# The order in which the sync queue loads the expert weights: down-projection loads trail the gate/up loads by one block, across the routing and expert phases

A Trainium2 kernel in raw Bass, reviewed for correctness before it was run.

## The reference

~~~python
import jax, jax.numpy as jnp
from jax import lax
import numpy as np
D_MODEL = 1024
BATCH = 1
SEQ = 512
DEPTH = 1
CHUNK = 64
CONV_WIDTH = 512
CONV_KERNEL = 31
RWKV_WIDTH = 512
RWKV_HEAD = 64
RWKV_HEADS = RWKV_WIDTH // RWKV_HEAD
LORA_W = 64
LORA_A = 64
LORA_G = 128
N_EXPERTS = 64
TOP_K = 8
N_GROUPS = 8
TOPK_GROUPS = 4
D_EXPERT = 256
D_SHARED = 256
ROUTED_SCALE = 2.5
EXPERT_BLOCK = 256
RMS_EPS = 1e-6
LN_EPS = 1e-5
GN_EPS = 64e-5
COL_CONV = 2 * CONV_WIDTH
COL_RWKV = 3 * RWKV_WIDTH + LORA_W + LORA_A + LORA_G
COL_GATE = 2 * D_MODEL
D_IN = COL_CONV + COL_RWKV + COL_GATE
kernel_name = 'hybrid_conv_rwkv7_moe_stream_encoder'
def rmsnorm(x, g):
    x32 = x.astype(jnp.float32)
    y = x32 * lax.rsqrt(jnp.mean(x32 * x32, axis=-1, keepdims=True) + RMS_EPS)
    return (y * g.astype(jnp.float32)).astype(x.dtype)
def layernorm(x, g, b):
    x32 = x.astype(jnp.float32)
    mu = jnp.mean(x32, axis=-1, keepdims=True)
    var = jnp.mean(jnp.square(x32 - mu), axis=-1, keepdims=True)
    y = (x32 - mu) * lax.rsqrt(var + LN_EPS) * g.astype(jnp.float32) + b.astype(jnp.float32)
    return y.astype(x.dtype)
def conformer_conv(zc, conv_w, conv_b, ln_g, ln_b, p_conv):
    u = zc[..., :CONV_WIDTH] * jax.nn.sigmoid(zc[..., CONV_WIDTH:])
    u = lax.conv_general_dilated(
        u, conv_w[:, None, :], window_strides=(1,),
        padding=[(CONV_KERNEL - 1, 0)],
        dimension_numbers=('NWC', 'WIO', 'NWC'),
        feature_group_count=CONV_WIDTH) + conv_b
    u = jax.nn.silu(layernorm(u, ln_g, ln_b))
    return u @ p_conv
def rwkv7_time_mix(zr, mu, w0, w2, a0, a2, g2, k_k, k_a, r_k, gn_g, gn_b, p_rwkv):
    B, S, _ = zr.shape
    f32 = jnp.float32
    prev = jnp.pad(zr, ((0, 0), (1, 0), (0, 0)))[:, :S]
    zr = zr + (prev - zr) * mu
    RW = RWKV_WIDTH
    r, k, v, wd, ad, gd = jnp.split(
        zr, [RW, 2 * RW, 3 * RW, 3 * RW + LORA_W, 3 * RW + LORA_W + LORA_A], axis=-1)
    w = -jax.nn.softplus(-(w0 + jnp.tanh(wd) @ w2)) - 0.5
    decay = jnp.exp(-jnp.exp(w.astype(f32)))
    a = jax.nn.sigmoid(a0 + ad @ a2)
    g = jax.nn.sigmoid(gd) @ g2
    kk = k * k_k
    k = k * (1.0 + (a - 1.0) * k_a)
    def heads(t):
        return t.astype(f32).reshape(B, S, RWKV_HEADS, RWKV_HEAD)
    r, k, v, kk, a, decay = (heads(t) for t in (r, k, v, kk, a, decay))
    kk = kk * lax.rsqrt(jnp.maximum(jnp.sum(kk * kk, axis=-1, keepdims=True), 1e-24))
    def step(state, inp):
        r_t, w_t, k_t, v_t, kk_t, a_t = inp
        sa = jnp.einsum('bhvk,bhk->bhv', state, -kk_t)
        state = (state * w_t[:, :, None, :]
                 + sa[..., None] * (kk_t * a_t)[:, :, None, :]
                 + v_t[..., None] * k_t[:, :, None, :])
        y_t = jnp.einsum('bhvk,bhk->bhv', state, r_t)
        return state, y_t
    xs = tuple(jnp.moveaxis(t, 1, 0) for t in (r, decay, k, v, kk, a))
    state0 = jnp.zeros((B, RWKV_HEADS, RWKV_HEAD, RWKV_HEAD), f32)
    _, y = lax.scan(step, state0, xs)
    y = jnp.moveaxis(y, 0, 1)
    mu_y = jnp.mean(y, axis=-1, keepdims=True)
    var_y = jnp.mean(jnp.square(y - mu_y), axis=-1, keepdims=True)
    y = ((y - mu_y) * lax.rsqrt(var_y + GN_EPS)).reshape(B, S, RW)
    y = y * gn_g.astype(f32) + gn_b.astype(f32)
    y = y + (jnp.sum(r * k * r_k.astype(f32), axis=-1, keepdims=True) * v).reshape(B, S, RW)
    return (y.astype(zr.dtype) * g) @ p_rwkv
def mixing_sublayer(h, w_in, mu_shift, conv_w, conv_b, conv_ln_g, conv_ln_b, p_conv,
                    w0, w2, a0, a2, g2, k_k, k_a, r_k, gn_g, gn_b, p_rwkv, w_o):
    z = h @ w_in
    zc, zr, zg = jnp.split(z, [COL_CONV, COL_CONV + COL_RWKV], axis=-1)
    y_conv = conformer_conv(zc, conv_w, conv_b, conv_ln_g, conv_ln_b, p_conv)
    y_rwkv = rwkv7_time_mix(zr, mu_shift, w0, w2, a0, a2, g2, k_k, k_a, r_k, gn_g, gn_b, p_rwkv)
    g_conv, g_rwkv = jnp.split(jax.nn.sigmoid(zg), 2, axis=-1)
    return (g_conv * y_conv + g_rwkv * y_rwkv) @ w_o
def moe_ffn(h, w_router, b_router, we_gate, we_up, we_down, ws_gate, ws_up, ws_down):
    B, S, D = h.shape
    t = h.reshape(-1, D)
    n = t.shape[0]
    f32 = jnp.float32
    per_grp = N_EXPERTS // N_GROUPS
    scores = jax.nn.sigmoid((t @ w_router).astype(f32))
    biased = scores + b_router.astype(f32)
    grp_score = lax.top_k(biased.reshape(n, N_GROUPS, per_grp), 2)[0].sum(-1)
    _, top_grp = lax.top_k(grp_score, TOPK_GROUPS)
    grp_mask = jnp.any(top_grp[:, :, None] == jnp.arange(N_GROUPS), axis=1)
    masked = jnp.where(jnp.repeat(grp_mask, per_grp, axis=1), biased, -jnp.inf)
    _, idx = lax.top_k(masked, TOP_K)
    sel = jnp.take_along_axis(scores, idx, axis=1)
    gate = sel / jnp.sum(sel, axis=-1, keepdims=True) * ROUTED_SCALE
    n_assign = n * TOP_K
    flat_e = idx.reshape(-1)
    order = jnp.argsort(flat_e)
    e_sorted = flat_e[order]
    tok = order // TOP_K
    counts = jnp.bincount(flat_e, length=N_EXPERTS)
    padded = (counts + EXPERT_BLOCK - 1) // EXPERT_BLOCK * EXPERT_BLOCK
    pad_end = jnp.cumsum(padded)
    pad_start = pad_end - padded
    start = jnp.cumsum(counts) - counts
    dest = pad_start[e_sorted] + jnp.arange(n_assign) - start[e_sorted]
    n_blocks = -(-n_assign // EXPERT_BLOCK) + N_EXPERTS
    buf = jnp.zeros((n_blocks * EXPERT_BLOCK, D), t.dtype).at[dest].set(t[tok])
    blk_expert = jnp.minimum(
        jnp.searchsorted(pad_end, jnp.arange(n_blocks) * EXPERT_BLOCK, side='right'),
        N_EXPERTS - 1)
    def expert_block(args):
        xb, e = args
        return (jax.nn.silu(xb @ we_gate[e]) * (xb @ we_up[e])) @ we_down[e]
    yb = lax.map(expert_block, (buf.reshape(n_blocks, EXPERT_BLOCK, D), blk_expert))
    y = yb.reshape(-1, D)[dest] * gate.reshape(-1)[order][:, None].astype(t.dtype)
    routed = jax.ops.segment_sum(y, tok, num_segments=n)
    shared = (jax.nn.silu(t @ ws_gate) * (t @ ws_up)) @ ws_down
    return (routed + shared).reshape(B, S, D)
def setup_inputs(seed: int = 0) -> dict:
    key = jax.random.key(seed)
    keys = jax.random.split(key, 40)
    counter = [0]
    def nk():
        k = keys[counter[0]]
        counter[0] += 1
        return k
    def nrm(shape, scale):
        return jax.random.normal(nk(), shape, jnp.float32) * scale
    def gain(shape):
        return 1.0 + nrm(shape, 0.05)
    L, D, CW, RW = DEPTH, D_MODEL, CONV_WIDTH, RWKV_WIDTH
    return {
        'x': nrm((BATCH, SEQ, D), 1.0),
        'c': nrm((BATCH, D), 1.0),
        'w_ada': nrm((L, D, 6 * D), 0.5 * D ** -0.5),
        'b_ada': nrm((L, 6 * D), 0.02),
        'norm_mix_pre': gain((L, D)),
        'norm_mix_post': gain((L, D)),
        'norm_ffn_pre': gain((L, D)),
        'norm_ffn_post': gain((L, D)),
        'w_in': nrm((L, D, D_IN), D ** -0.5),
        'mu_shift': jax.random.uniform(nk(), (L, COL_RWKV), jnp.float32),
        'conv_w': nrm((L, CONV_KERNEL, CW), CONV_KERNEL ** -0.5),
        'conv_b': nrm((L, CW), 0.02),
        'conv_ln_g': gain((L, CW)),
        'conv_ln_b': nrm((L, CW), 0.02),
        'p_conv': nrm((L, CW, D), CW ** -0.5),
        'w0': nrm((L, RW), 1.0) - 1.5,
        'w2': nrm((L, LORA_W, RW), LORA_W ** -0.5),
        'a0': nrm((L, RW), 0.5),
        'a2': nrm((L, LORA_A, RW), 0.5 * LORA_A ** -0.5),
        'g2': nrm((L, LORA_G, RW), LORA_G ** -0.5),
        'k_k': 0.85 + nrm((L, RW), 0.05),
        'k_a': gain((L, RW)),
        'r_k': nrm((L, RWKV_HEADS, RWKV_HEAD), 0.1),
        'gn_g': gain((L, RW)),
        'gn_b': nrm((L, RW), 0.02),
        'p_rwkv': nrm((L, RW, D), RW ** -0.5),
        'w_o': nrm((L, D, D), D ** -0.5),
        'w_router': nrm((L, D, N_EXPERTS), D ** -0.5),
        'b_router': nrm((L, N_EXPERTS), 0.01),
        'we_gate': nrm((L, N_EXPERTS, D, D_EXPERT), D ** -0.5),
        'we_up': nrm((L, N_EXPERTS, D, D_EXPERT), D ** -0.5),
        'we_down': nrm((L, N_EXPERTS, D_EXPERT, D), D_EXPERT ** -0.5),
        'ws_gate': nrm((L, D, D_SHARED), D ** -0.5),
        'ws_up': nrm((L, D, D_SHARED), D ** -0.5),
        'ws_down': nrm((L, D_SHARED, D), D_SHARED ** -0.5),
    }
def reference(x, c, w_ada, b_ada, norm_mix_pre, norm_mix_post, norm_ffn_pre, norm_ffn_post,
              w_in, mu_shift, conv_w, conv_b, conv_ln_g, conv_ln_b, p_conv,
              w0, w2, a0, a2, g2, k_k, k_a, r_k, gn_g, gn_b, p_rwkv, w_o,
              w_router, b_router, we_gate, we_up, we_down, ws_gate, ws_up, ws_down):
    for l in range(DEPTH):
        mod = jax.nn.silu(c) @ w_ada[l] + b_ada[l]
        sh1, sc1, gt1, sh2, sc2, gt2 = (m[:, None, :] for m in jnp.split(mod, 6, axis=-1))
        h = rmsnorm(x, norm_mix_pre[l]) * (1.0 + sc1) + sh1
        y = mixing_sublayer(h, w_in[l], mu_shift[l], conv_w[l], conv_b[l], conv_ln_g[l],
                            conv_ln_b[l], p_conv[l], w0[l], w2[l], a0[l], a2[l], g2[l],
                            k_k[l], k_a[l], r_k[l], gn_g[l], gn_b[l], p_rwkv[l], w_o[l])
        x = x + gt1 * rmsnorm(y, norm_mix_post[l])
        h = rmsnorm(x, norm_ffn_pre[l]) * (1.0 + sc2) + sh2
        y = moe_ffn(h, w_router[l], b_router[l], we_gate[l], we_up[l], we_down[l],
                    ws_gate[l], ws_up[l], ws_down[l])
        x = x + gt2 * rmsnorm(y, norm_ffn_post[l])
    return x
_drawn_inputs = setup_inputs
def setup_inputs(seed=0):
    import zlib
    import numpy as np
    out = dict(_drawn_inputs(seed))
    spreads = {}
    factors = {'norm_ffn_post': 4.123, 'conv_b': 2.874, 'conv_ln_b': 3.646, 'k_k': 3.247, 'gn_b': 5.184}
    for name, (base, spread) in spreads.items():
        noise = np.random.default_rng([zlib.crc32(name.encode()), seed]).standard_normal(out[name].shape)
        drawn = base * np.exp(spread * noise) if base else spread * noise
        out[name] = __import__('jax').numpy.asarray(drawn.astype(out[name].dtype))
    for name, factor in factors.items():
        out[name] = (out[name] * factor).astype(out[name].dtype)
    return out
~~~

## The kernel before

This version passed the check below.

Parts that the change does not touch are left out, as marked.

~~~python
from contextlib import ExitStack
import concourse.bass as bass
from concourse import mybir
F32 = mybir.dt.float32
F32R = mybir.dt.float32r
BF16 = mybir.dt.bfloat16
I32 = mybir.dt.int32
U32 = mybir.dt.uint32
ALU = mybir.AluOpType
ACT = mybir.ActivationFunctionType
AX = mybir.AxisListType
P = 128
D = 1024
S = 512
KD = D // P
NT = S // P
CW = 512
CK = 31
RW = 512
RT_ = RW // P
HEADS, HD = 8, 64
LORA_W, LORA_A, LORA_G = 64, 64, 128
COL_CONV = 2 * CW
COL_RWKV = 3 * RW + LORA_W + LORA_A + LORA_G
COL_GATE = 2 * D
NE, NG, PER, TOPK, TOPG = 64, 8, 8, 8, 4
DE = 256
SCALE = 2.5
RMS_EPS, LN_EPS, GN_EPS = 1e-6, 1e-5, 64e-5
DECAY = float(0.6065306597126334)
N = 512
# ... lines 32 to 43 left out
class Memory:
    def __init__(self, nc, stack):
        self.nc, self.stack, self.semaphores = nc, stack, []
    def sb(self, name, shape, dtype=F32):
        return self.stack.enter_context(self.nc.sbuf_tensor(name, shape, dtype))
    def bank(self, name, shape=None):
        return self.stack.enter_context(self.nc.psum_tensor(name, shape or [P, N], F32))
    def sem(self, name):
        self.semaphores.append(self.nc.alloc_semaphore(name=name))
# ... lines 53 to 56 left out
VEC_ROWS = [("mu_shift", COL_RWKV // P), ("conv_b", 4), ("conv_ln_g", 4), ("conv_ln_b", 4), ("w0", 4),
            ("a0", 4), ("k_k", 4), ("k_a", 4), ("r_k", 4), ("gn_g", 4), ("gn_b", 4)]
VEC_AT = {}
# ... lines 60 to 63 left out
N_VEC = _row
N_TAP = CK * (CW // P)
GAINS = ["norm_mix_pre", "norm_mix_post", "norm_ffn_pre", "norm_ffn_post"]
ADA = 6 * D // N
N_WIDE = ADA + 2 * len(GAINS)
IN_SLICES = ([(o, N) for o in range(0, COL_CONV, N)]
# ... lines 70 to 72 left out
STREAM = [("ada", i) for i in range(4)]
_ada = 4
for _i in range(len(IN_SLICES)):
    STREAM.append(("in", _i))
    if _i >= 1 and _ada < ADA:
        STREAM.append(("ada", _ada))
        _ada += 1
# ... lines 80 to 82 left out
STREAM_AT = {item: n for n, item in enumerate(STREAM)}
RING1 = 3
PAIR = 2 * P
FIRST = 4
DIRECT = 2
Z_TILES = [(s, t) for s, (_, w) in enumerate(IN_SLICES) for t in range(w // P)]
NZ_RWKV, NZ_CONV, NZ_GATE = COL_RWKV // P, COL_CONV // P, COL_GATE // P
Z_KINDS = ([("value", i) for i in range(NZ_CONV // 2)] + [("sigmoid", i) for i in range(NZ_CONV // 2)]
           + [("rwkv", i) for i in range(3 * RW // P)] + [("gate", i) for i in range(NZ_GATE)]
           + [("rwkv", i) for i in range(3 * RW // P, NZ_RWKV)])
TAPS_A_TILE = 6
TAPS = CK * (CW // P)
def mod_part(keep, i):
    return keep.mod[:, i * N:i * N + N] if i < ADA - 2 else keep.gate2[:, (i - ADA + 2) * N:(i - ADA + 3) * N]
def project(nc, w, keep, mix):
    with ExitStack() as stack:
        m = Memory(nc, stack)
        with ExitStack() as first_use:
            mf = Memory(nc, first_use)
            ring = mf.sb("ring1", [P, RING1, KD, N])
# ... lines 103 to 200 left out
        def _(act):
# ... lines 202 to 241 left out
            for n, (s, t) in enumerate(Z_TILES):
# ... lines 243 to 254 left out
                else:
                    if i == NZ_GATE - 2:
                        act.wait_ge(s_glu, RT_)
                    act.activation(mix.gates[:, i, :], z[:, :], ACT.Sigmoid).then_inc(s_zA, 1)
                if n % 2 and n // 2 + 2 < len(Z_TILES) // 2:
                    split(n // 2 + 2)
                if t == 3 and 1 <= s <= ADA - 4:
                    gain_copy(s + 3)
        @block.tensor
        def _(pe):
# ... lines 265 to 323 left out
            for n, (s, t) in enumerate(Z_TILES):
# ... lines 325 to 334 left out
                for k in range(KD):
                    if n == 0:
                        pe.wait_ge(s_hhi, k + 1)
                        pe.wait_ge(s_hlo, k + 1)
                    for i, (weights, h) in enumerate(((w_hi[:, n // 2 % 2, k, cs], h_hi), (w_hi[:, n // 2 % 2, k, cs], h_lo),
                                                      (w_lo[:, k, cs], h_hi))):
                        last = pe.matmul(pz[n % 3][:, :], weights, h[:, k, :],
                                         start=(k == 0 and i == 0), stop=(k == KD - 1 and i == 2))
                last.then_inc(s_z, 1)
                if t == 3 and 1 <= s <= ADA - 4:
                    gain_row(s + 3)
                    ada_direct(s + 3)
                    ada_sum(s + 3)
        @block.vector
        def _(dve):
# ... lines 350 to 416 left out
            for n, (s, t) in enumerate(Z_TILES):
# ... lines 418 to 422 left out
                elif kind == "sigmoid":
                    nc.vector.tensor_tensor(upad[:, i, CK - 1:], upad[:, i, CK - 1:], glu[:, i % 2, :],
                                            ALU.mult).then_inc(s_glu, 1)
                if t == 0 and 1 <= s <= ADA - 4:
                    ada_partial(s + 3)
                elif t == 3 and 1 <= s <= ADA - 4:
                    mod_row(s + 3)
                if n + 1 == NZ_CONV:
                    dve.wait_ge(s_const, 5)
                    dve.wait_ge(s_glu, RT_)
                elif n + 1 > NZ_CONV and t:
                    conv_taps(made, min(TAPS, made + TAPS_A_TILE))
                    made = min(TAPS, made + TAPS_A_TILE)
            assert made == TAPS
def rwkv(nc, w, keep, mix):
    with ExitStack() as stack:
        m = Memory(nc, stack)
        T4 = [P, RT_, S]
        PER_C = [P, NT, HEADS, P]
        A, aB = m.sb("A_T", T4), m.sb("aB", T4)
        XS, XTS = m.sb("X", PER_C), m.sb("XT", PER_C)
        ABT, ABR = m.sb("AB_before", PER_C), m.sb("AB_upto", PER_C)
# ... lines 445 to 458 left out
        B = 32
        L32, X32 = m.sb("L32", [P, B, B]), m.sb("X32", [P, B, B])
        rank1 = m.sb("rank1", [P, 256])
        Z = L32[:, :, :].rearrange("p a b -> p (a b)").rearrange("p (h t) -> p h t", h=HEADS)
        x32_flat = X32[:, :, :].rearrange("p a b -> p (a b)")
        G = x32_flat[:, 0:RW]
# ... lines 465 to 468 left out
        AKR = spill[:, 2048:3072].rearrange("p (h t) -> p h t", h=HEADS)
        K_tok = spill[:, 3072:3584]
        AKT = mix.zr[:, 12:14, :].rearrange("p a s -> p (a s)").rearrange("p (h t) -> p h t", h=HEADS)
        KV = keep.mod[:, 0:3 * RT_ * HD].rearrange("p (c r v) -> p c r v", c=3, r=RT_)
# ... lines 473 to 518 left out
        LAST_C = NT - 1
        KINDS = 3
        mix.spilled = nc.dram_tensor("gate_columns", (P, NZ_GATE // 2, S), F32, kind="Internal").ap()
# ... lines 522 to 730 left out
        def _(pe):
            pe.wait_ge(s_w, 48)
            pe.wait_ge(s_act, 2)
            for j, (weights, inputs) in enumerate(((loras[0:LORA_W, :], zr[0:LORA_W, 12, :]), (loras[LORA_W:P, :], zr[LORA_W:P, 12, :]),
                                                   (g2[:, :], zr[:, 13, :]))):
                for r in range(RT_):
                    if j:
                        pe.wait_ge(s_loraA, RT_ * (j - 1) + r + 1)
                    pe.matmul(bank(r), weights[:, r * P:(r + 1) * P], inputs, start=True, stop=True).then_inc(s_lora, 1)
                if j == 0:
                    pe.wait_ge(s_io, 10)
# ... lines 742 to 759 left out
            for r in range(RT_):
                pe.wait_ge(s_aop, r + 1)
                pe.wait_ge(s_bop, r + 1)
                for c in range(NT):
                    for q in range(2):
                        mm = operand((r, q), aB, A, c, tiles(2 * c + q)[:, r, :])
                    if r == RT_ - 1:
                        mm.then_inc(s_T, 1)
            def turn(source, dst, c):
                for r in range(RT_):
                    mm = pe.transpose(tiles(dst)[:, r, :], source[:, r, span(c)], keep.ident[:, :])
                return mm
            def turn_k(c):
                if c:
                    pe.wait_ge(s_KVA, 2 * c)
                turn(k_, 2, c).then_inc(s_K, 1)
            def turn_v(c):
                if c == LAST_C:
                    pe.wait_ge(s_UV, 1)
                elif c:
                    pe.wait_ge(s_BA, c)
                turn(v_, 3, c).then_inc(s_V, 1)
            def turn_b(c):
                pe.wait_ge(s_Bs, c + 1)
                pe.wait_ge(s_Y0A, c + 1)
                turn(aB, 3, c).then_inc(s_B, 1)
            def pairs(c, kind):
                lhs, rhs = ((k_, A), (k_, r_), (aB, r_))[kind]
# ... lines 788 to 876 left out
            def y(c):
# ... lines 878 to 881 left out
                for r in range(RT_):
                    if c:
                        pe.matmul(tiles(3)[:, r, :], Mbd[:, r, :], r_[:, r, span(c)], start=True, stop=False)
                    for q in range(2):
                        mm = pe.matmul(tiles(3)[:, r, :], Upad[:, 2 * r + q, :], ABR[:, c, RT_ * q + r, :],
                                       start=(c == 0 and q == 0), stop=(q == 1))
                mm.then_inc(s_Y, 1)
            pe.wait_ge(s_TA, NT)
# ... lines 890 to 950 left out
        def _(dve):
            link = Link(dve, s_v)
            V = nc.vector
# ... lines 954 to 1021 left out
            def mask(c, kind):
                dve.wait_ge(s_pair, KINDS * c + kind + 1)
                if kind == 0 and c:
                    dve.wait_ge(s_G0, c)
                elif kind == 1 and c:
                    dve.wait_ge(s_Y0, c)
                elif kind == 1:
# ... lines 1029 to 1033 left out
            for j in range(B - 1):
# ... lines 1035 to 1041 left out
                else:
                    added.then_inc(s_sub, 1)
                if 4 <= j and (j - 4) % 4 == 0 and (j - 4) // 4 < 2 * KINDS:
                    mask((j - 4) // 4 // KINDS, (j - 4) // 4 % KINDS)
                if j < B - 2:
# ... lines 1047 to 1137 left out
def merge(nc, w, keep, mix):
    with ExitStack() as stack:
# ... lines 1140 to 1158 left out
        s_root = m.sem("p3_inverse_root")
        s_y = m.sem("p3_rwkv_out")
        s_p = m.sem("p3_projected")
        s_pV = m.sem("p3_projected_taken")
# ... lines 1163 to 1202 left out
        def _(act):
# ... lines 1204 to 1214 left out
            for t in range(NT):
                act.wait_ge(s_o, 2 * t + 2)
                for half in range(2):
                    act.wait_ge(s_y, RT_)
                    if t or half:
                        link.wait()
# ... lines 1221 to 1235 left out
        def _(pe):
# ... lines 1237 to 1239 left out
            def square_sums():
                for r in range(RT_):
                    pe.wait_ge(s_sq, r + 1)
                    pe.matmul(bank[r][:, :], headones[:, :], sq[:, r, :], start=True, stop=True).then_inc(s_var, 1)
            for j, (p_w, src, s_in, s_ready) in enumerate(((p_conv, co, s_pc, None), (p_rwkv, y, s_pr, s_y))):
                pe.wait_ge(s_in, 16)
                if s_ready:
# ... lines 1247 to 1269 left out
        def _(dve):
            link = Link(dve, s_v)
            V = nc.vector
# ... lines 1273 to 1292 left out
            for r in range(RT_):
# ... lines 1294 to 1297 left out
                link(V.tensor_tensor(y[:, r, :], y[:, r, :], mix.bonus[:, r, :], ALU.add))
                V.tensor_tensor(y[:, r, :], y[:, r, :], mix.gate_r[:, r, :], ALU.mult).then_inc(s_y, 1)
                if r < 3:
                    gate_product(3 + r)
# ... lines 1302 to 1314 left out
                dve.wait_ge(s_x1, t + 1)
                link(V.scalar_tensor_tensor(out=h2(t), in0=x[:, t, :], scalar=rstd[:, 1, t:t + 1], in1=g2row,
                                            op0=ALU.mult, op1=ALU.mult))
                V.tensor_tensor(h2(t), h2(t), shift, ALU.add).then_inc(s_h2, 1)
MAXB = NE + S * TOPK // P - 1
NO_TOKEN, NO_ROW = 8 * S, 16 * S * TOPK
BIG = 1e30
def route(nc, w, keep, moe):
    with ExitStack() as stack:
        m = Memory(nc, stack)
        scratch = m.sb("scratch4", [P, 5 * D])
        spare = [0]
        def old(*shape):
            size = 1
            for n in shape:
                size *= n
            spare[0] += size
            assert spare[0] <= 5 * D
            flat = scratch[:, spare[0] - size:spare[0]]
            names = "abc"[:len(shape)]
            if len(shape) == 1:
                return flat
            return flat.rearrange("p (%s) -> p %s" % (" ".join(names), " ".join(names)), **dict(zip(names, shape)))
        h2 = moe.xg
        h2T = m.sb("h2T", [P, KD, S])
        br = m.sb("b_router", [P, NE])
        ws = m.sb("ws", [P, 2, KD, DE])
        sig, gu = m.sb("sig4", [P, 2, DE]), m.sb("gu4", [P, 2, DE])
        hT = m.sb("hT4", [P, 2, 2, P])
        E = [P, NT, NE]
        wsd, wr, g8 = old(2, D), old(KD, NE), old(NT, NG, 8)
        scores, biased, sel, gated, left, rank, resets = (old(NT, NE) for _ in range(7))
        gs, top4, top8 = (m.sb(n, [P, NT, 8]) for n in ("gs", "top4", "top8"))
        gleft = m.sb("gleft", [P, NT, NG])
        gmask = m.sb("gmask", [P, NT, NG])
        total, over = m.sb("total", [P, NT]), m.sb("over", [P, NT])
        toki, tokf, pi, pf = m.sb("toki", [P, NT], I32), m.sb("tokf", [P, 3, NT]), m.sb("pi", [P, 1], I32), m.sb("pf", [P, 1])
        iota_i = m.sb("iota_i", [P, S], I32)
        values = m.sb("table_values", [P, NT * NE, 3])
        colf, before = m.sb("colf4", [P, P]), m.sb("before", [P, P])
        cnt, more, ends, done_, part = (old(NE) for _ in range(5))
        bf = m.sb("bf", [P, 4])
        bank = [m.bank(f"d{i}") for i in range(8)]
        s_h, s_wr, s_ws = [m.sem(f"p4_h2_{t}_in") for t in range(NT)], m.sem("p4_router_in"), m.sem("p4_shared_in")
        s_io = m.sem("p4_iotas")
        s_t, s_tA, s_tV = m.sem("p4_h2_turned"), m.sem("p4_h2T_by_scalar"), m.sem("p4_h2T_by_vector")
        s_lg, s_sc = m.sem("p4_logits"), m.sem("p4_scores")
        s_sel, s_tri = m.sem("p4_selected"), m.sem("p4_before_mask")
        s_pos, s_blk, s_blkp = m.sem("p4_places"), m.sem("p4_blocks"), m.sem("p4_blocks_turned")
        s_s, s_sA, s_sV = m.sem("p4_shared_up"), m.sem("p4_shared_sigmoid"), m.sem("p4_shared_hidden")
        s_ht, s_htA = m.sem("p4_hidden_turned"), m.sem("p4_hiddenT")
        s_dn, s_dnA = m.sem("p4_shared_down"), m.sem("p4_shared_out")
        s_v = m.sem("p4_vector_chain")
        block = stack.enter_context(nc.Block())
        @block.sync
        def _(sp):
            for t in range(NT):
                sp.dma_start(h2[:, t, :], keep.h2_dram[t * P:(t + 1) * P, :]).then_inc(s_h[t], 16)
            sp.dma_start(wr[:, :, :], w["w_router"][0].rearrange("(k p) n -> p k n", p=P)).then_inc(s_wr, 16)
            sp.dma_start(br[:, :], w["b_router"][0].rearrange("(a n) -> a n", a=1).to_broadcast([P, NE])).then_inc(s_wr, 16)
            for j, name in enumerate(("ws_gate", "ws_up")):
                sp.dma_start(ws[:, j, :, :], w[name][0].rearrange("(k p) n -> p k n", p=P)).then_inc(s_ws, 16)
            sp.dma_start(wsd[:, :, :], w["ws_down"][0].rearrange("(k p) n -> p k n", p=P)).then_inc(s_ws, 16)
            for b in range(moe.RING):
                moe.load_gate_up(sp, b, b)
                moe.load_down(sp, b, b)
        @block.gpsimd
        def _(pool):
            pool.iota(toki[:, :], [[P, NT]], base=0, channel_multiplier=1).then_inc(s_io, 1)
            pool.iota(pi[:, :], [[0, 1]], base=0, channel_multiplier=1).then_inc(s_io, 1)
            pool.iota(iota_i[:, :], [[1, S]], base=0, channel_multiplier=0).then_inc(s_io, 1)
            pool.memset(resets[:, :, :], 1.0).then_inc(s_io, 1)
            pool.memset(moe.offsets[:, 0:1], float(NO_TOKEN)).then_inc(s_io, 1)
            pool.memset(moe.offsets[:, 1:2], float(NO_ROW)).then_inc(s_io, 1)
            pool.wait_ge(s_io, 6)
            pool.memset(resets[:, :, 0:1], 0.0).then_inc(s_io, 1)
        @block.scalar
        def _(act):
            for t in range(NT):
                act.wait_ge(s_t, 2 * t + 1)
                act.activation(h2T[:, 0:4, t * P:(t + 1) * P], bank[0][:, :].rearrange("p (k s) -> p k s", k=4),
                               ACT.Copy).then_inc(s_tA, 1)
            act.wait_ge(s_lg, 1)
            act.activation(scores[:, :, :], bank[2][:, 0:NT * NE].rearrange("p (t e) -> p t e", t=NT),
                           ACT.Sigmoid).then_inc(s_sc, 1)
            def sigmoid(t):
                act.wait_ge(s_s, t + 1)
                if t >= 2:
                    act.wait_ge(s_sV, t - 1)
                act.activation(sig[:, t % 2, :], bank[4 + t % 2][:, 0:DE], ACT.Sigmoid).then_inc(s_sA, 1)
            sigmoid(0)
            for t in range(NT):
                if t < NT - 1:
                    sigmoid(t + 1)
                act.wait_ge(s_ht, t + 1)
                if t >= 2:
                    act.wait_ge(s_dn, t - 1)
                act.activation(hT[:, t % 2, :, :], bank[3][:, 0:2 * P].rearrange("p (k s) -> p k s", k=2),
                               ACT.Copy).then_inc(s_htA, 1)
                act.wait_ge(s_dn, t + 1)
                for half in range(2):
                    act.activation(moe.shared[:, t, half * N:half * N + N], bank[6 + half][:, :], ACT.Copy).then_inc(s_dnA, 1)
        @block.tensor
        def _(pe):
            for t in range(NT):
                pe.wait_ge(s_h[t], 16)
                for half in range(2):
                    if t:
                        pe.wait_ge((s_tA, s_tV)[half], t)
                    for k in range(4):
                        c0 = (half * 4 + k) * P
                        mm = pe.transpose(bank[half][:, k * P:(k + 1) * P], h2[:, t, c0:c0 + P], keep.ident[:, :])
                    mm.then_inc(s_t, 1)
            pe.wait_ge(s_wr, 32)
            pe.wait_ge(s_tA, NT)
            pe.wait_ge(s_tV, NT)
            for t in range(NT):
                for k in range(KD):
                    mm = pe.matmul(bank[2][:, t * NE:(t + 1) * NE], h2T[:, k, t * P:(t + 1) * P], wr[:, k, :],
                                   start=(k == 0), stop=(k == KD - 1))
            mm.then_inc(s_lg, 1)
            pe.wait_ge(s_ws, 48)
            def shared_up(t):
                if t >= 2:
                    pe.wait_ge(s_sV, t - 1)
                for k in range(KD):
                    mm = pe.matmul(bank[4 + t % 2][:, :], h2T[:, k, t * P:(t + 1) * P], ws[:, :, k, :],
                                   start=(k == 0), stop=(k == KD - 1))
                mm.then_inc(s_s, 1)
            def shared_down(t):
                pe.wait_ge(s_sV, t + 1)
# ... lines 1446 to 1482 left out
        def _(dve):
            link = Link(dve, s_v)
            V = nc.vector
# ... lines 1486 to 1583 left out
def plan_experts(nc, m, w, keep, moe):
    moe.RING = 4
    with ExitStack() as first_use:
        raw = Memory(nc, first_use)
        gate_up = [moe.x1] + [raw.sb(f"gate_up{i}", [P, NT, D]) for i in range(1, moe.RING)]
    low = [moe.low0] + [m.sb(f"gate_up_low{i}", [P, 2, KD, DE], F32R) for i in range(1, moe.RING)]
    moe.gate_up = [t[:, :, :].rearrange("p a d -> p (a d)").rearrange("p (j k n) -> p j k n", j=2, k=KD) for t in gate_up]
    moe.low = low
    moe.down = m.sb("down_ring", [P, moe.RING, 2, D])
    moe.place = m.sb("place", [P, NT, NE])
    moe.parts = m.sb("table_parts", [P, NT, NE, 3, 3], BF16)
# ... lines 1595 to 1598 left out
    moe.offsets = m.sb("offsets", [P, 2])
    moe.s_gate_up = [m.sem(f"expert_gate_up{i}_in") for i in range(moe.RING)]
    moe.s_down = [m.sem(f"expert_down{i}_in") for i in range(moe.RING)]
    moe.rows = nc.dram_tensor("expert_rows", (S * TOPK, D), F32, kind="Internal").ap()
    halves = [w["we_gate"][0].rearrange("e (p k) n -> e p k n", k=KD), w["we_up"][0].rearrange("e (p k) n -> e p k n", k=KD)]
    last = w["we_down"][0].rearrange("e (p k) n -> e p k n", k=2)
    def of(part, expert):
        return part[expert] if isinstance(expert, int) else part[bass.ds(expert, 1)].rearrange("a p k n -> (a p) k n")
    def load_gate_up(engine, expert, slot):
        for j, part in enumerate(halves):
            engine.dma_start(moe.gate_up[slot][:, j, :, :], of(part, expert)).then_inc(moe.s_gate_up[slot], 16)
    def load_down(engine, expert, slot):
        engine.dma_start(moe.down[:, slot, :, :], of(last, expert)).then_inc(moe.s_down[slot], 16)
    moe.load_gate_up, moe.load_down = load_gate_up, load_down
def experts(nc, w, keep, moe):
    with ExitStack() as stack:
        m = Memory(nc, stack)
        RING = moe.RING
# ... lines 1617 to 1631 left out
        ph, pid = m.bank("ph"), m.bank("pid")
        s_gather, s_scatter = m.sem("p5_gather_may_start"), m.sem("p5_scatter_may_start")
        s_hot = m.sem("p5_one_hot")
        s_hi, s_lo = m.sem("p5_weights_high"), m.sem("p5_weights_low")
        s_id = m.sem("p5_numbers_product")
        s_sum = m.sem("p5_numbers_whole")
        s_num, s_rows = m.sem("p5_token_numbers"), m.sem("p5_row_numbers")
        s_xg = [m.sem(f"p5_gathered{i}") for i in range(4)]
        s_x = m.sem("p5_x_turned")
        s_xhi, s_xlo = m.sem("p5_x_high"), m.sem("p5_x_low")
        s_gu = m.sem("p5_gate_up")
        s_sig, s_t, s_hid = m.sem("p5_sigmoid"), m.sem("p5_silu"), m.sem("p5_hidden")
        s_h, s_hA = m.sem("p5_hidden_turned"), m.sem("p5_hiddenT")
        s_y, s_yA, s_yV = m.sem("p5_down"), m.sem("p5_y_by_scalar"), m.sem("p5_y_by_vector")
        s_x1 = m.sem("p5_x1_in")
        s_out = [m.sem(f"p5_scattered{i}") for i in range(2)]
        block = stack.enter_context(nc.Block())
        MAIN = NE - 4
        STEPS = (MAXB + 3) // 4 * 4
        PIECES = 4
        def exact(ap):
            return ap.bitcast(F32)
        def piece(i):
            return slice(i * KD // PIECES, (i + 1) * KD // PIECES)
        def steps(engine, stages, last=None):
            most = max(lead for lead, _ in stages)
            for i in range(-most, 4):
                for lead, code in stages:
                    if i + lead >= 0 and (i >= 0 or i + lead < lead):
                        code(i + lead, i + lead, True)
            with engine.Fori(1, MAIN // 4) as turn:
                for u in range(4):
                    for lead, code in stages:
                        code(4 * turn + (u + lead), u + lead, True)
            count = engine.value_load(moe.n_blocks[0:1, 0:1], min_val=NE, max_val=MAXB)
            with engine.Fori(MAIN // 4, STEPS // 4) as turn:
                with engine.If(4 * turn < count):
                    for u in range(4):
                        for lead, code in stages:
                            with engine.If(4 * turn + (u + lead) < count):
                                code(4 * turn + (u + lead), u + lead, False)
                                if last is not None and lead == 0:
                                    last(4 * turn + u, u)
        def split_of(engine, semaphore, b, i):
            engine.wait_ge(semaphore, PIECES * b + (i + 1))
        def taken(engine, semaphore, b, back):
            if isinstance(b, int) and b < back:
                return
            engine.wait_ge(semaphore, b - back + 1)
        def slot_done(engine, semaphores, b, u, per):
            if isinstance(b, int):
                engine.wait_ge(semaphores[b % 4], per * (b // 4 + 1))
            else:
                engine.wait_ge(semaphores[u % 4], per // 4 * b + (per - per // 4 * (u % 4)))
        def scattered(engine, b, u):
            if isinstance(b, int):
                engine.wait_ge(s_out[b % 2], 16 * (b // 2 + 1))
            else:
                engine.wait_ge(s_out[u % 2], 8 * b + (16 - 8 * (u % 2)))
        def left(engine, b, u):
            if isinstance(b, int) and b < 2:
                return
            scattered(engine, b - 2, u % 2)
        @block.sync
        def _(sp):
            with sp.Fori(1, NE // RING) as turn:
                for u in range(RING):
                    sp.wait_ge(s_gu, RING * turn + (u - RING + 1))
                    moe.load_gate_up(sp, RING * turn + u, u)
                    sp.wait_ge(s_y, RING * turn + (u - RING + 1))
                    moe.load_down(sp, RING * turn + u, u)
            count = sp.value_load(moe.n_blocks[0:1, 0:1], min_val=NE, max_val=MAXB)
            with sp.Fori(NE // RING, STEPS // RING) as turn:
                with sp.If(RING * turn < count):
                    for u in range(RING):
                        with sp.If(RING * turn + u < count):
                            expert = sp.value_load(moe.blocks[0:1, 0, bass.ds(RING * turn + u, 1)], min_val=0, max_val=NE - 1)
                            sp.wait_ge(s_gu, RING * turn + (u - RING + 1))
                            moe.load_gate_up(sp, expert, u)
                            sp.wait_ge(s_y, RING * turn + (u - RING + 1))
                            moe.load_down(sp, expert, u)
            sp.wait_ge(s_y, count)
            sp.dma_start(moe.x1[:, :, :], keep.x1_dram.rearrange("(t p) d -> p t d", p=P)).then_inc(s_x1, 16)
            sp.wait_ge(s_x1, 16)
        @block.gpsimd
        def _(pool):
            last_token, last_row = pool.to_reg(S - 1), pool.to_reg(S * TOPK - 1)
            def carry_wait(semaphore, b, place):
                taken(pool, semaphore, b, 1)
                nc.gpsimd.tensor_tensor(carrier[0:1, place:place + 1], moe.offsets[0:1, 0:1], moe.offsets[0:1, 0:1],
                                        ALU.add).then_inc(semaphore, 1)
            def gather(b, u, first):
                pool.wait_ge(s_num, b + 1)
                taken(pool, s_x, b, 4)
                carry_wait(s_gather, b, 0)
                pool.indirect_dma_start(moe.xg[:, u % 4, :], None, keep.h2_dram,
                                        bass.IndirectOffsetOnAxis(tokens[:, u % 4, 0:1], 0),
                                        bounds_check=last_token, oob_is_err=False).then_inc(s_xg[u % 4], 16)
            def scatter(b, u, first):
                pool.wait_ge(s_rows, b + 1)
                pool.wait_ge(s_yA, b + 1)
                pool.wait_ge(s_yV, b + 1)
                carry_wait(s_scatter, b, 1)
                pool.indirect_dma_start(moe.rows, bass.IndirectOffsetOnAxis(row_ids[:, u % 4, 0:1], 0), y[:, u % 2, :], None,
                                        bounds_check=last_row, oob_is_err=False).then_inc(s_out[u % 2], 16)
            steps(pool, [(4, gather), (0, scatter)], lambda b, u: scattered(pool, b, u))
        @block.scalar
        def _(act):
            def high(i):
                def code(b, u, first):
                    if i == 0:
                        slot_done(act, moe.s_gate_up, b, u, 32)
                        taken(act, s_gu, b, 2)
                    act.activation(w_hi[:, u % 2, :, piece(i), :], moe.gate_up[u % RING][:, :, piece(i), :], ACT.Copy).then_inc(s_hi, 1)
                return code
            def sigmoid(b, u, first):
                act.wait_ge(s_gu, b + 1)
                taken(act, s_hid, b, 2)
                act.activation(sig[:, u % 2, :], pgu[u % 2][:, 0:DE], ACT.Sigmoid).then_inc(s_sig, 1)
            def x_high(b, u, first):
                act.wait_ge(s_x, b + 1)
                taken(act, s_gu, b, 2)
                for half in range(2):
                    act.activation(x_hi[:, u % 2, 4 * half:4 * half + 4, :], px[half][:, :].rearrange("p (k s) -> p k s", k=4),
                                   ACT.Copy).then_inc(s_xhi, 1)
            def hiddenT(b, u, first):
                act.wait_ge(s_h, b + 1)
                taken(act, s_y, b, 2)
                act.activation(hT[:, u % 2, :, :], ph[:, 0:2 * P].rearrange("p (k s) -> p k s", k=2), ACT.Copy).then_inc(s_hA, 1)
            def y_half(b, u, first):
                act.wait_ge(s_y, b + 1)
                left(act, b, u)
                act.activation(y[:, u % 2, 0:N], py[0][:, :], ACT.Copy).then_inc(s_yA, 1)
            steps(act, [(2, high(0)), (2, high(1)), (0, hiddenT), (2, high(2)), (2, high(3)), (1, sigmoid), (2, x_high), (0, y_half)])
        @block.tensor
        def _(pe):
            def gate_up(part):
                def code(b, u, first):
# ... lines 1770 to 1772 left out
                    for i in range(part * PIECES // 2, (part + 1) * PIECES // 2):
                        split_of(pe, s_hi, b, i)
                        split_of(pe, s_lo, b, i)
                        for k in range(i * KD // PIECES, (i + 1) * KD // PIECES):
                            for n, (x, weights) in enumerate(((x_hi, w_hi[:, u % 2, :, k, :]), (x_lo, w_hi[:, u % 2, :, k, :]),
                                                              (x_hi, moe.low[u % RING][:, :, k, :]))):
                                mm = pe.matmul(pgu[u % 2][:, :], x[:, u % 2, k, :], weights, start=(k == 0 and n == 0),
                                               stop=(k == KD - 1 and n == 2))
                    if part == 1:
                        mm.then_inc(s_gu, 1)
                return code
            def turn_x(b, u, first):
                slot_done(pe, s_xg, b, u, 16)
                if not (isinstance(b, int) and b == 0):
                    pe.wait_ge(s_xlo, 2 * b)
                rows = moe.xg[:, u % 4, :].rearrange("p (d k) -> p k d", k=KD)
# ... lines 1789 to 1804 left out
            def down(b, u, first):
# ... lines 1806 to 1808 left out
                slot_done(pe, moe.s_down, b, u, 16)
                weights = moe.down[:, u % RING, :, :]
                for half in range(2):
                    for k in range(2):
                        mm = pe.matmul(py[half][:, :], hT[:, u % 2, k, :], weights[:, k, half * N:half * N + N],
                                       start=(k == 0), stop=(k == 1))
                mm.then_inc(s_y, 1)
            steps(pe, [(1, gate_up(0)), (0, turn_hidden), (1, gate_up(1)), (2, turn_x), (4, numbers), (0, down)])
        @block.vector
        def _(dve):
            V = nc.vector
# ... lines 1820 to 1823 left out
            def hidden(b, u, first):
                dve.wait_ge(s_gu, b + 1)
                dve.wait_ge(s_t, b + 1)
                taken(dve, s_h, b, 2)
                V.tensor_tensor(hid[:, u % 2, :], sig[:, u % 2, :], pgu[u % 2][:, DE:2 * DE], ALU.mult).then_inc(s_hid, 1)
            def low(i):
                def code(b, u, first):
                    split_of(dve, s_hi, b, i)
                    V.tensor_tensor(moe.low[u % RING][:, :, piece(i), :], moe.gate_up[u % RING][:, :, piece(i), :],
                                    exact(w_hi[:, u % 2, :, piece(i), :]), ALU.subtract).then_inc(s_lo, 1)
                return code
# ... lines 1835 to 1849 left out
            def places(b, u, first):
                expert, start = b, 0
                if not first:
                    expert = dve.value_load(moe.blocks[0:1, 0, bass.ds(b, 1)], min_val=0, max_val=NE - 1)
                    start = dve.value_load(moe.blocks[0:1, 1, bass.ds(b, 1)], min_val=0, max_val=S - P)
# ... lines 1855 to 1859 left out
            def y_half(b, u, first):
                dve.wait_ge(s_y, b + 1)
                left(dve, b, u)
                V.tensor_copy(y[:, u % 2, N:2 * N], py[1][:, :]).then_inc(s_yV, 1)
            steps(dve, [(2, low(0)), (2, low(1)), (4, places), (2, low(2)), (1, silu), (1, hidden), (2, low(3)), (2, x_low), (4, numbers),
                        (1, row_numbers), (0, y_half)])
def combine(nc, w, keep, moe, out):
    with ExitStack() as stack:
        m = Memory(nc, stack)
        H = TOPK // 2
# ... lines 1870 to 1879 left out
        s_pair, s_tree = m.sem("p6_pairs"), m.sem("p6_tree")
        s_y, s_gt = m.sem("p6_y"), m.sem("p6_y_gated")
        s_half, s_whole, s_r = m.sem("p6_half_squares"), m.sem("p6_squares"), m.sem("p6_rstd")
        s_o, s_st = m.sem("p6_out"), m.sem("p6_stored")
# ... lines 1884 to 1886 left out
        LAST = NT - 1
# ... lines 1888 to 1919 left out
        def _(act):
            link = Link(act, s_a)
            for t in range(NT):
                act.wait_ge(s_y, 2 * t + 1)
                if t:
                    link.wait()
                act.activation(sq[:, 0, :], y[:, t, cols(0)], ACT.Square, accum_out=first[:, t, 0:1]).then_inc(s_half, 1)
                act.wait_ge(s_half, t + 1)
                link.sign(act.activation(first[:, t, 1:2], first[:, t, 0:1], ACT.Copy, bias=D * RMS_EPS))
                act.wait_ge(s_y, 2 * t + 2)
                link(act.activation(sq[:, 1, :], y[:, t, cols(1)], ACT.Square, accum_out=second[:, t:t + 1]))
                act.activation(whole[:, t:t + 1], second[:, t:t + 1], ACT.Identity, bias=first[:, t, 1:2]).then_inc(s_whole, 1)
        @block.vector
        def _(dve):
            V = nc.vector
# ... lines 1935 to 1943 left out
            def add(t, half):
                dve.wait_ge(s_tree, trees[1])
                dve.wait_ge(s_sum, 2 * t + half + 1)
                V.tensor_tensor(y[:, t, cols(half)], rows[:, t, H, cols(half)], bank[2 * t + half][:, :], ALU.add).then_inc(s_y, 1)
            def gated(t, half):
                dve.wait_ge(s_y, 2 * t + half + 1)
                V.scalar_tensor_tensor(out=scaled[:, t, cols(half)], in0=y[:, t, cols(half)], scalar=D ** 0.5, in1=gt[:, cols(half)],
                                       op0=ALU.mult, op1=ALU.mult).then_inc(s_gt, 1)
# ... lines 1952 to 1974 left out
def layer(nc, w, out):
    with ExitStack() as stack:
# ... lines 1977 to 1985 left out
        keep.x1_dram = nc.dram_tensor("x1_rows", (S, D), F32, kind="Internal").ap()
        keep.h2_dram = nc.dram_tensor("h2_rows", (S, D), F32, kind="Internal").ap()
        with ExitStack() as mix_stack:
            mm = Memory(nc, mix_stack)
            mix = Names()
# ... lines 1991 to 2001 left out
        moe.shared = m.sb("shared", [P, NT, D])
        with ExitStack() as first_use:
            moe.x1 = Memory(nc, first_use).sb("x1_again", [P, NT, D])
        moe.low0 = m.sb("gate_up_low0", [P, 2, KD, DE], F32R)
        with ExitStack() as moe_stack:
            me = Memory(nc, moe_stack)
            plan_experts(nc, me, w, keep, moe)
# ... lines 2009 to 2011 left out
_INS = ["x", "c", "w_ada", "b_ada", "norm_mix_pre", "norm_mix_post", "norm_ffn_pre", "norm_ffn_post", "w_in",
# ... lines 2013 to 2015 left out
def kernel(**inputs):
    import numpy as np
    import concourse.bacc as bacc
    from concourse.bass_utils import run_bass_kernel_spmd
    nc = bacc.Bacc("TRN2", target_bir_lowering=False, num_devices=1)
    arrays, w = {}, {}
    for name in _INS:
        a = np.ascontiguousarray(inputs[name])
        arrays[f"in_{name}"] = a
        w[name] = nc.dram_tensor(f"in_{name}", a.shape, mybir.dt.from_np(a.dtype), kind="ExternalInput").ap()
    out = nc.dram_tensor("out_rows", (1, S, D), F32, kind="ExternalOutput").ap()
# ... lines 2027 to 2030 left out
~~~

## The change

Each expert block needs its gate and up weights well before its down weights, because they are first split into high and low parts. The change issues the gate/up load of block b ahead of the down load of block b-1, so the sync queue no longer makes the next gate/up load wait on the more recent down product. The routing phase preloads four gate/up slots and three down slots. The expert phase peels blocks 4 to 7, loops over blocks 8 to 63, and closes with the one down load still outstanding.

~~~diff
--- before.py
+++ after.py
@@ -1376,9 +1376,10 @@
                 sp.dma_start(ws[:, j, :, :], w[name][0].rearrange("(k p) n -> p k n", p=P)).then_inc(s_ws, 16)
             sp.dma_start(wsd[:, :, :], w["ws_down"][0].rearrange("(k p) n -> p k n", p=P)).then_inc(s_ws, 16)
             for b in range(moe.RING):
                 moe.load_gate_up(sp, b, b)
-                moe.load_down(sp, b, b)
+                if b < moe.RING - 1:
+                    moe.load_down(sp, b, b)
         @block.gpsimd
         def _(pool):
             pool.iota(toki[:, :], [[P, NT]], base=0, channel_multiplier=1).then_inc(s_io, 1)
             pool.iota(pi[:, :], [[0, 1]], base=0, channel_multiplier=1).then_inc(s_io, 1)
@@ -1693,14 +1694,21 @@
                 return
             scattered(engine, b - 2, u % 2)
         @block.sync
         def _(sp):
-            with sp.Fori(1, NE // RING) as turn:
+            def weights(b, u):
+                sp.wait_ge(s_gu, b + (1 - RING))
+                moe.load_gate_up(sp, b, u)
+                if not (isinstance(b, int) and b == RING):
+                    sp.wait_ge(s_y, b - RING)
+                moe.load_down(sp, b - 1, (u - 1) % RING)
+            for u in range(RING):
+                weights(RING + u, u)
+            with sp.Fori(2, NE // RING) as turn:
                 for u in range(RING):
-                    sp.wait_ge(s_gu, RING * turn + (u - RING + 1))
-                    moe.load_gate_up(sp, RING * turn + u, u)
-                    sp.wait_ge(s_y, RING * turn + (u - RING + 1))
-                    moe.load_down(sp, RING * turn + u, u)
+                    weights(RING * turn + u, u)
+            sp.wait_ge(s_y, NE - RING)
+            moe.load_down(sp, NE - 1, (NE - 1) % RING)
             count = sp.value_load(moe.n_blocks[0:1, 0:1], min_val=NE, max_val=MAXB)
             with sp.Fori(NE // RING, STEPS // RING) as turn:
                 with sp.If(RING * turn < count):
                     for u in range(RING):
~~~

## The check

The check is the build for the chip, then a run in the instruction-level simulator with its race detector on. The run must end, and the outputs must be finite and agree with the reference within bounds. The ways it can end:

A. it passes
B. a data race: two accesses to the same memory (SBUF, PSUM or DRAM) that nothing orders, a PSUM bank conflict among them
C. a semaphore race: a wait that different increments can meet, or an increment or clear that is not ordered with a wait and can change what the wait sees
D. deadlock or hang: instructions wait on each other for ever, whether the build finds the cycle, the simulator stops, or the run times out
E. NaN or inf turns up in an output or on the way
F. wrong values: finite, but they differ from the reference by more than the check allows
G. a read of memory that was never written or still holds another tile's data, or an access out of bounds
H. the build refuses the kernel: no space, an operand or instruction that the hardware rules do not allow, or a check of the builder such as low-precision accumulation
I. the chip stops the program with an error

## The review, before the run

**Coverage of down loads.** The routing phase issues down 0, 1 and 2 under `if b < moe.RING - 1`. The peeled calls `weights(RING + u, u)` have b = 4..7 and load down 3..6. `Fori(2, NE // RING)` has b = 8..63 and loads down 7..62. The trailing `moe.load_down(sp, NE - 1, (NE - 1) % RING)` loads 63. Each block from 0 to 63 appears exactly once. Gate/up is 0..3, then 4..7, then 8..63, also once each.

**Slots.** Block b-1 must land in slot (b-1) % 4. Since u = b % 4, `(u - 1) % RING` is right; u = 0 gives 3 in Python. The last load uses 63 % 4 = 3.

**Reuse of `moe.down`.** The only reader is PE's `down`, whose last matmul increments `s_y`. Loading block b-1 overwrites block b-5, which is finished when `s_y` is at least b-4, and the code waits `sp.wait_ge(s_y, b - RING)`. At b = 5 it waits for 1 and overwrites block 0. At b = 8 it waits for 4 and overwrites block 3. At the end it waits for 60 and overwrites block 59. At b = 4 the wait is skipped, and slot 3 has had no earlier load or reader.

**Reuse of `gate_up` and the aliased `low`.** `b + (1 - RING)` is b-3, the old threshold. PE's `s_gu` for block b-4 follows its waits on `s_hi` and `s_lo`, so the ScalarE and VectorE reads are also finished. This is unchanged.

**Semaphore counts.** `slot_done(pe, moe.s_down, b, u, 16)` expects 16·(b//4+1) for each slot. Slot 3 gets block 3 as its first increment, now from the expert phase, so `down(3)` waiting for 16 still matches. The Trainium skill's page "DMA: Bandwidth & Descriptors" warns that two transfers in flight on one semaphore can satisfy a wait early. Here the next down load on a slot is issued only after the previous one's consumer has run, so only one is in flight. The two gate/up transfers of a block share a semaphore, but the wait is for the full 32.

**Deadlock.** This place deserves the least trust, because the issue order of one queue changed.
- At the `s_gu >= b-3` wait, gate/up through b-1 and down through b-2 have been issued. PE needs gate/up b-4, in its iteration b-5, and the downs before that through b-6.
- At the `s_y >= b-4` wait, gate/up through b has been issued. `down(b-5)` needs ScalarE's `hiddenT(b-5)`, which sits after `high(0)` and `high(1)` of block b-3. That block is loaded.
- At startup, `s_gu >= 1` needs only gate/up 0 and its gathered rows. Then down 3 is issued long before PE's `down(3)`.
- At the end, `s_y >= 60` needs ScalarE to reach block 61, and gate/up through 63 has been issued. The old loop also ended on `s_y >= 60`.

**Dynamic tail.** It starts at b = 64 with `s_gu >= 61` and `s_y >= 61`. All 64 earlier pairs have been issued by then, so the slot order holds. `count` is at least 64, so `down(63)` always consumes the last peeled load. The final load into `moe.x1` still follows `s_y >= count`.

**Build.** Peeled calls pass Python integers and take `part[expert]`. Loop calls pass an expression; `b - 1` spans 7..62, inside the 64 experts. Subtraction on such expressions is already used in `taken` (`b - back + 1`). `isinstance(b, int)` guards only the first call. SP evaluates a few more register expressions per trip, which is a small build risk. No on-chip storage is added.

**Routing phase.** In the lines shown, nothing there reads `moe.down` or waits on `moe.s_down`. Omitted lines are a small residual risk.

**Numerics.** The same bytes reach the same slots before the same matmuls, so results do not change.

Chances: A 94%, B 1%, C 1%, D 1.5%, E 0.2%, F 0.7%, G 0.5%, H 1%, I 0.1%.

Forecast: A

## The result

The version passed the check. It also gave the right result on a Trainium2 chip.

## An earlier try

An earlier version of this change produced NaN or inf:

~~~text
NonfiniteError: expert_rows has 524288 nan elements, 100%
~~~

From that version to this one:

~~~diff
--- before.py
+++ after.py
@@ -1371,19 +1371,20 @@
             for t in range(NT):
                 sp.dma_start(h2[:, t, :], keep.h2_dram[t * P:(t + 1) * P, :]).then_inc(s_h[t], 16)
             sp.dma_start(wr[:, :, :], w["w_router"][0].rearrange("(k p) n -> p k n", p=P)).then_inc(s_wr, 16)
             sp.dma_start(br[:, :], w["b_router"][0].rearrange("(a n) -> a n", a=1).to_broadcast([P, NE])).then_inc(s_wr, 16)
             for j, name in enumerate(("ws_gate", "ws_up")):
                 sp.dma_start(ws[:, j, :, :], w[name][0].rearrange("(k p) n -> p k n", p=P)).then_inc(s_ws, 16)
             sp.dma_start(wsd[:, :, :], w["ws_down"][0].rearrange("(k p) n -> p k n", p=P)).then_inc(s_ws, 16)
             for b in range(moe.RING):
                 moe.load_gate_up(sp, b, b)
-                moe.load_down(sp, b, b)
+                if b < moe.RING - 1:
+                    moe.load_down(sp, b, b)
         @block.gpsimd
         def _(pool):
             pool.iota(toki[:, :], [[P, NT]], base=0, channel_multiplier=1).then_inc(s_io, 1)
             pool.iota(pi[:, :], [[0, 1]], base=0, channel_multiplier=1).then_inc(s_io, 1)
             pool.iota(iota_i[:, :], [[1, S]], base=0, channel_multiplier=0).then_inc(s_io, 1)
             pool.memset(resets[:, :, :], 1.0).then_inc(s_io, 1)
             pool.memset(moe.offsets[:, 0:1], float(NO_TOKEN)).then_inc(s_io, 1)
             pool.memset(moe.offsets[:, 1:2], float(NO_ROW)).then_inc(s_io, 1)
             pool.wait_ge(s_io, 6)
@@ -1688,24 +1689,31 @@
                 engine.wait_ge(s_out[b % 2], 16 * (b // 2 + 1))
             else:
                 engine.wait_ge(s_out[u % 2], 8 * b + (16 - 8 * (u % 2)))
         def left(engine, b, u):
             if isinstance(b, int) and b < 2:
                 return
             scattered(engine, b - 2, u % 2)
         @block.sync
         def _(sp):
-            with sp.Fori(1, NE // RING) as turn:
+            def weights(b, u):
+                sp.wait_ge(s_gu, b + (1 - RING))
+                moe.load_gate_up(sp, b, u)
+                if not (isinstance(b, int) and b == RING):
+                    sp.wait_ge(s_y, b - RING)
+                moe.load_down(sp, b - 1, (u - 1) % RING)
+            for u in range(RING):
+                weights(RING + u, u)
+            with sp.Fori(2, NE // RING) as turn:
                 for u in range(RING):
-                    sp.wait_ge(s_gu, RING * turn + (u - RING + 1))
-                    moe.load_gate_up(sp, RING * turn + u, u)
-                    sp.wait_ge(s_y, RING * turn + (u - RING + 1))
-                    moe.load_down(sp, RING * turn + u, u)
+                    weights(RING * turn + u, u)
+            sp.wait_ge(s_y, NE - RING)
+            moe.load_down(sp, NE - 1, (NE - 1) % RING)
             count = sp.value_load(moe.n_blocks[0:1, 0:1], min_val=NE, max_val=MAXB)
             with sp.Fori(NE // RING, STEPS // RING) as turn:
                 with sp.If(RING * turn < count):
                     for u in range(RING):
                         with sp.If(RING * turn + u < count):
                             expert = sp.value_load(moe.blocks[0:1, 0, bass.ds(RING * turn + u, 1)], min_val=0, max_val=NE - 1)
                             sp.wait_ge(s_gu, RING * turn + (u - RING + 1))
                             moe.load_gate_up(sp, expert, u)
                             sp.wait_ge(s_y, RING * turn + (u - RING + 1))
@@ -1727,19 +1735,19 @@
                 pool.indirect_dma_start(moe.xg[:, u % 4, :], None, keep.h2_dram,
                                         bass.IndirectOffsetOnAxis(tokens[:, u % 4, 0:1], 0),
                                         bounds_check=last_token, oob_is_err=False).then_inc(s_xg[u % 4], 16)
             def scatter(b, u, first):
                 pool.wait_ge(s_rows, b + 1)
                 pool.wait_ge(s_yA, b + 1)
                 pool.wait_ge(s_yV, b + 1)
                 carry_wait(s_scatter, b, 1)
                 pool.indirect_dma_start(moe.rows, bass.IndirectOffsetOnAxis(row_ids[:, u % 4, 0:1], 0), y[:, u % 2, :], None,
-                                        bounds_check=last_row, oob_is_err=False, compute_op=ALU.add).then_inc(s_out[u % 2], 16)
+                                        bounds_check=last_row, oob_is_err=False).then_inc(s_out[u % 2], 16)
             steps(pool, [(4, gather), (0, scatter)], lambda b, u: scattered(pool, b, u))
         @block.scalar
         def _(act):
             def high(i):
                 def code(b, u, first):
                     if i == 0:
                         slot_done(act, moe.s_gate_up, b, u, 32)
                         taken(act, s_gu, b, 2)
                     act.activation(w_hi[:, u % 2, :, piece(i), :], moe.gate_up[u % RING][:, :, piece(i), :], ACT.Copy).then_inc(s_hi, 1)
~~~

## Which parts matter

Each of these was run through the same check:

- the change without its part at lines 1380 to 1380 (from `moe.load_down(sp, b, b)`) of the kernel before: failed with a data race ("RaceCondition: Single-core race (core 0) / WRITE(down_ring) without proper synchronization with prior op WRITE(down_ring) that updates expert_down3_in to 16, but this WRITE only waited on expert_down3_in >= 0 since its last clear or decrement (4 increments before that are not counted). Both are SDMA packets (numbered per (queue, engine) ring, over the whole run, in the order their producers registered them): prior is packets on HWDGE queue of SP (qSPDynamicHW) engines 0,1,2,3,4,5,6,7,8,9,10,11,12,13,14,15 (#66 on engine 0); current is packets on HWDGE qu")
- the change without its part at lines 1697 to 1702 (from `with sp.Fori(1, NE // RING) as turn:`) of the kernel before: deadlocked ("DeadlockException: Deadlock detected! / simulate(): machine quiescent with 21 timeline(s) still parked — deadlock: /   core 0 I-4489: parked on SemWait { wait: SyncWait { sync_type: semaphore, id: 216, ant_name: Some("p5_down"), wait_mode: sem_ge_reg, wait_value: None, wait_reg: Some("SP_tmp_4440") }, receive_overhead_ns: 0 }")

## Why

Both edits must hold together: the routing phase gives up one down load, and the expert phase takes it over one block late. The runs with a part left out show that neither edit holds alone.

**Each down load happens once.** Routing issues blocks 0 to 2 under `if b < moe.RING - 1`. The peeled `weights(RING + u, u)` calls issue 3 to 6, the loop 7 to 62, and `moe.load_down(sp, NE - 1, (NE - 1) % RING)` issues 63.

- With the routing guard left out, routing also loads block 3 into slot 3. The call with b = 4 then loads it again and, by `not (isinstance(b, int) and b == RING)`, waits on no down product. The detector reported two writes of `down_ring`. The earlier one "updates expert_down3_in to 16", and the later one "only waited on expert_down3_in >= 0".
- The skipped wait would have been for `b - RING` = 0, which holds nothing back. The load at b = 4 therefore relies on slot 3 having no earlier load. The guard in the other block is what makes that true.

**No down load is missing.** With the expert-phase part left out, the old loop loads downs from block 4 on, and nobody loads block 3.

- In the sync queue's first trip at u = 3, the wait comes first: `s_y` must reach 4·1 + (3 - 4 + 1) = 4. `load_down` of block 7, the first load of slot 3, stands after it.
- On PE, `down(3)` waits at `slot_done(pe, moe.s_down, b, u, 16)` for 16 on slot 3's semaphore. Its `mm.then_inc(s_y, 1)`, the fourth increment, stands after that wait.
- The sync queue therefore waits for PE's increment, and PE waits for a load behind the sync queue's wait. The message shows the SP wait on `p5_down` but not its value; the number 4 comes from the code.

**Reuse of a slot.** Loading block b-1 overwrites block b-5, whose `down` is increment b-4 of `s_y`. The line `sp.wait_ge(s_y, b - RING)` asks for exactly that, and the last load asks for 60 before it overwrites block 59. A threshold one lower would let the load run under PE's reads (not run). The slot `(u - 1) % RING` matches b-1; plain `u` would send the weights to the wrong slot (not run).

**No new cycle.** The wait for `s_y >= b-4` stands after the gate/up load of block b. Its increment comes from `down(b-5)`, which needs `hiddenT(b-5)` on ScalarE. That stands behind `high(0)` and `high(1)` of block b-3, already loaded. The passing run confirms that the order ends.

**Hand-over to the dynamic tail.** The tail starts at block 64 with waits for 61. All 64 loads of each kind are issued before it, so the next load on each slot is in block order.

**The earlier try** did not contain the new load order. In the lines its diff shows, it differs from the passing kernel before only by `compute_op=ALU.add` on the scatter into `moe.rows`. An accumulating DMA reads its destination, as the Trainium skill's "DMA: Bandwidth & Descriptors" states. `expert_rows` is an Internal tensor that no printed line fills first, and the simulator fills unwritten memory with NaN. That run therefore says nothing for or against the load order.

**Not settled.** Neither the saved time nor the need to peel four calls was measured or tested. The reported 524288 elements are fewer than the tensor's 4096 × 1024, and what the count covers is not shown.

## On a chip

A simulator pass alone leaves open the real completion order of DMAs. The Trainium skill's "DMA: Bandwidth & Descriptors" says that two transfers in flight on one semaphore can meet a wait early; the code keeps one down load in flight per slot and waits for the full 32 on the two gate/up loads. The right result reported on a Trainium2 chip agrees with this, but nothing shown tells whether the new order is faster.

## The review in hindsight

The forecast was right, and two steps decided it. The first was the coverage count: "Each block from 0 to 63 appears exactly once." The two runs with a part left out are the two ways to break that sentence: block 3 loaded twice gave the race, and block 3 never loaded gave the deadlock.

The second was the note on the skipped wait: "At b = 4 the wait is skipped, and slot 3 has had no earlier load or reader." This is the condition that failed when the routing guard was left out.

The deadlock section placed each wait behind the loads already issued and followed PE's `down(b-5)` back to ScalarE's `high` of block b-3. The passing run bears that out. The review treated the routing edit and the b = 4 exception in separate paragraphs and did not say that the routing edit alone, or the expert-phase edit alone, would fail, which is a gap in presentation and no error of reasoning.

## What to carry to other kernels

When a load moves from one block of code to another, list every trip's load by number across all blocks: a load issued twice raced here, and a load issued by nobody deadlocked. A first load of a slot that waits for no reader relies on no earlier load or reader of that slot being left unordered with it, so check the two edits as a pair. For a ring, write down which block each load overwrites and compare the wait with the number of that block's last reader's increment. An accumulating DMA reads its destination, so the destination needs defined contents first.
